# A change to a kernel

A Trainium2 kernel in raw Bass. Each change is traced through the code before it is run; then its result is given, and at the end why.

## The inputs

From the reference program:

~~~python
D_MODEL = 1024
BATCH = 1
SEQ = 512
DEPTH = 2
DEC_BATCH = 8
DEC_SEQ = 8
PAST_LEN = 2048
PAGE_SIZE = 128
N_HEADS = 16
HEAD_DIM = D_MODEL // N_HEADS
KV_HEADS = 2
GROUP = N_HEADS // KV_HEADS
IDX_HEADS = 8
IDX_DIM = 64
TOPK_MAX = 256
WINDOW = 128
N_BUCKETS = 32
MAX_DISTANCE = 128
D_FF = 2688
RMS_EPS = 1e-6
Q_BLOCK = 128
N_A_LAYERS = (DEPTH + 1) // 2
N_B_LAYERS = DEPTH // 2
QW = N_HEADS * HEAD_DIM
KVW = KV_HEADS * HEAD_DIM
A_SPLITS = (QW, QW + KVW, QW + 2 * KVW, QW + 2 * KVW + IDX_HEADS * IDX_DIM,
            QW + 2 * KVW + IDX_HEADS * IDX_DIM + IDX_DIM)
A_IN = A_SPLITS[-1] + IDX_HEADS
B_SPLITS = (QW, QW + KVW)
B_IN = QW + 2 * KVW
NEG = float(np.finfo(np.float32).min)
kernel_name = 'hybrid_dsa_swa_macaron_step'
_drawn_inputs = setup_inputs
def setup_inputs(seed: int = 0) -> dict:
    key = jax.random.key(seed)
    ks = jax.random.split(key, 18)
    n_pages = PAST_LEN // PAGE_SIZE
    n_pool = (5 * DEC_BATCH * n_pages) // 4
    def nrm(k, shape, scale=1.0):
        return jax.random.normal(k, shape, jnp.float32) * scale
    page_table = jax.random.permutation(ks[5], n_pool)[:DEC_BATCH * n_pages].reshape(DEC_BATCH, n_pages).astype(jnp.int32)
    return {
        'x_prompt': nrm(ks[0], (BATCH, SEQ, D_MODEL)),
        'x_sample': nrm(ks[1], (DEC_BATCH, DEC_SEQ, D_MODEL)),
        'cache_kv': nrm(ks[2], (N_A_LAYERS, n_pool, PAGE_SIZE, 2, KV_HEADS, HEAD_DIM)),
        'cache_idx': nrm(ks[3], (N_A_LAYERS, n_pool, PAGE_SIZE, IDX_DIM)),
        'state_win_kv': nrm(ks[4], (N_B_LAYERS, DEC_BATCH, WINDOW, 2, KV_HEADS, HEAD_DIM)),
        'page_table': page_table,
        'rel_bias': nrm(ks[6], (N_BUCKETS, N_HEADS), 0.5),
        'ffn_norm': 1.0 + nrm(ks[7], (DEPTH, 2, D_MODEL), 0.1),
        'ffn_w_gate': nrm(ks[8], (DEPTH, 2, D_MODEL, D_FF), D_MODEL ** -0.5),
        'ffn_w_up': nrm(ks[9], (DEPTH, 2, D_MODEL, D_FF), D_MODEL ** -0.5),
        'ffn_w_down': nrm(ks[10], (DEPTH, 2, D_FF, D_MODEL), D_FF ** -0.5),
        'mix_norm': 1.0 + nrm(ks[11], (DEPTH, D_MODEL), 0.1),
        'a_w_in': nrm(ks[12], (N_A_LAYERS, D_MODEL, A_IN), D_MODEL ** -0.5),
        'a_w_out': nrm(ks[13], (N_A_LAYERS, QW, D_MODEL), QW ** -0.5),
        'b_w_in': nrm(ks[14], (N_B_LAYERS, D_MODEL, B_IN), D_MODEL ** -0.5),
        'b_w_out': nrm(ks[15], (N_B_LAYERS, QW, D_MODEL), QW ** -0.5),
        'b_sinks': nrm(ks[16], (N_B_LAYERS, N_HEADS)),
        'final_norm': 1.0 + nrm(ks[17], (D_MODEL,), 0.1),
    }
def setup_inputs(seed=0):
    import zlib
    import numpy as np
    out = dict(_drawn_inputs(seed))
    spreads = {}
    factors = {'b_sinks': 5.248}
    for name, (base, spread) in spreads.items():
        noise = np.random.default_rng([zlib.crc32(name.encode()), seed]).standard_normal(out[name].shape)
        drawn = base * np.exp(spread * noise) if base else spread * noise
        out[name] = jnp.asarray(drawn.astype(out[name].dtype))
    for name, factor in factors.items():
        out[name] = (out[name] * factor).astype(out[name].dtype)
    return out
~~~

## The kernel

This version passes the check below. Parts that the changes do not touch are left out, as marked.

~~~python
import math
from contextlib import ExitStack
import concourse.bass as bass
import numpy as np
from concourse import mybir
F32 = mybir.dt.float32
F32R = mybir.dt.float32r
BF16 = mybir.dt.bfloat16
ALU = mybir.AluOpType
ACT = mybir.ActivationFunctionType
AX = mybir.AxisListType.X
P = 128
D = 1024
ND = D // P
SEQ = 512
NQT = SEQ // P
NB, NT = 8, 8
NS = NB * NT
TOK = SEQ + NS
HALF = TOK // 2
NTT = -(-TOK // P)
FF = 2688
NF = FF // P
HEADS, HD, KVH = 16, 64, 2
GRP = HEADS // KVH
IH, IDIM = 8, 64
# ... lines 27 to 38 left out
NBUCK, MAXD = 32, 128
GW = 3 * P
SKEW = HEADS * GW
# ... lines 42 to 44 left out
RING = 3
DB = NF // RING
GU_CHUNKS, DN_CHUNKS = 2 * NF, ND * RING
A_CHUNKS, B_CHUNKS = 1 + IH // 2 + 2 + GRP, 2 + GRP
def layout():
    at, chunk, acc, event = {}, 0, 0, 1
    for name, chunks, accs, events in (
# ... lines 52 to 55 left out
        chunk, acc, event = chunk + chunks, acc + accs, event + events
    return at
class Steps:
    def __init__(self, eng, sem):
        self.eng, self.sem, self.n, self.i, self.per = eng, sem, 0, None, 0
    def mark(self, ins):
        ins.then_inc(self.sem, 1)
        self.n += 1
    def settle(self):
        self.eng.wait_ge(self.sem, self.n if self.i is None else self.i * self.per + self.n)
# ... lines 66 to 69 left out
        self.i, self.per, self.first = i, per, self.n
# ... lines 71 to 161 left out
def bass_hybrid_step(nc, io):
    at = layout()
    ctx = ExitStack()
    with ctx:
        def sb(c, name, shape, dt=F32):
            return c.enter_context(nc.sbuf_tensor(name, shape, dt))
        def sem(name):
            return ctx.enter_context(nc.semaphore(name))
        X = sb(ctx, "X", [P, ND, TOK])
        XH = sb(ctx, "XH", [P, ND, TOK], F32R)
        XL = sb(ctx, "XL", [P, ND, TOK], F32R)
# ... lines 173 to 175 left out
        ssum = sb(ctx, "ssum", [P, TOK])
        sq = sb(ctx, "sq", [P, TOK])
        ident = sb(ctx, "ident", [P, P])
        identb = sb(ctx, "identb", [P, P], BF16)
        ones = sb(ctx, "ones", [P, P])
        gains = sb(ctx, "gains", [P, 7 * ND])
        warm = sb(ctx, "warm", [P, 4])
        with ExitStack() as c:
            GH = sb(c, "GH", [P, NF, TOK], F32R)
            GL = sb(c, "GL", [P, NF, TOK], F32R)
            gs = sb(c, "gs", [P, 2, TOK])
            us = sb(c, "us", [P, TOK])
        with ExitStack() as c:
            xtok = sb(c, "xtok", [P, NTT, D])
            grows = sb(c, "grows", [7 * ND, P])
            tabx = sb(c, "tabx", [NBUCK + 1, HEADS])
            coef = sb(c, "coef", [NBUCK + 1, GW])
            gvec = sb(c, "gvec", [HEADS, GW])
        mixers = {L: mixer_memory(sb, L) for L in "AB"}
        psum = ctx.enter_context(nc.psum_tensor("psum", [P, 8, SEQ], F32))
        bank = [psum[:, k, :] for k in range(8)]
# ... lines 197 to 208 stand in the diff
        gain_ps, gain_set, g_ps, g_set, g_out = (sem("gain_ps"), sem("gain_set"), sem("g_ps"), sem("g_set"),
                                                 sem("g_out"))
        identb_in, kscr_in = sem("identb_in"), sem("kscr_in")
# ... lines 212 to 217 stand in the diff
            "kict_ps", "kic_set", "dots_ps", "r_set", "r_usedS", "r_usedP", "s_evac", "kvt_ps", "kvt_sb",
            "vnew_ps", "vnew_sb", "qbd_set", "pmask_set", "maskS_set", "selb_in", "qk_ps", "nm_set", "p_set",
            "pt_ps", "pt_evac", "pv_ps", "es_in", "es_set", "o_evac", "ot_ps", "ot_evac", "kv_in", "kv_in0",
            "kv_in1", "kv_in2", "ktS_ps", "ktS_evac", "qkS_ps", "nmS_set", "psS_set", "ptS_ps", "ptS_evac",
            "ptnS_evac", "pvS_ps", "esS_in", "esS_set", "osS_set", "otS_ps", "otS_evac", "cm_used")} for L in "AB"}
        MS["A"].update({k: sem(k + "A") for k in ("lists_set", "lists_in")})
        def used(n):
            return n + 1 + RING
        def over(name):
            n = dict(ffn=GU_CHUNKS + DN_CHUNKS, inA=A_CHUNKS, inB=B_CHUNKS, out=ND)
            return used(at[name][0] + n[name if name in n else name[:3]] - 1)
        def gh_base(name):
            return NF * int(name[3]) + 1
        norm_of = {0: 0, 1: 4, 2: 1, 3: 2, 4: 5, 5: 3}
        STAT = PS[3]
        def halves(ap):
            return ap.rearrange("p (h t) -> p h t", h=2)
        def gain(n, d):
            return gains[:, n * ND + d:n * ND + d + 1]
        def acc(k):
            return PS[k % RING][:, :, 0:HALF]
        block = ctx.enter_context(nc.Block())
        @block.sync
        def _(sp):
            def chunk(n, i, per, parts):
                s = n % RING
                sp.wait_ge(w_split, n + 1 + per * i)
                for dst, src in parts(WST[s]):
                    sp.dma_start(dst, src).then_inc(stage_in[s], 16)
            def cols(w, c0, width=P):
                v = w.rearrange("(b p) n -> p b n", p=P)
                def parts(st):
                    d = st[:, 0:ND * width].rearrange("p (b c) -> p b c", b=ND)
                    return [(d[h * 64:h * 64 + 64], v[h * 64:h * 64 + 64, :, bass.ds(c0, width)]) for h in range(2)]
                return parts
            def cols_of_group(w, g):
                v = w.rearrange("(b p) n -> p b n", p=P)
                def parts(st):
                    d = st[:, :].rearrange("p (b n c) -> p b n c", b=ND, n=KVH)
                    return [(d[:, :, n], v[:, :, (n * GRP + g) * HD:(n * GRP + g + 1) * HD]) for n in range(KVH)]
                return parts
            def ffn(name, l, s):
# ... lines 260 to 269 stand in the diff
                v = wd.rearrange("(q b p) n -> q p b n", q=RING, p=P)
                with sp.Fori(0, ND) as i:
                    for q in range(RING):
                        def parts(st):
                            d = st[:, 0:DB * P].rearrange("p (b c) -> p b c", b=DB)
                            return [(d[h * 64:h * 64 + 64], v[q, h * 64:h * 64 + 64, :, bass.ds(i * P, P)])
                                    for h in range(2)]
                        chunk(n0 + GU_CHUNKS + q, i, RING, parts)
            def project_out(name, w, first, last):
                n0 = at[name][0]
# ... lines 280 to 294 left out
            def kist(b):
                ms = MS["A"]
                if b == 0:
                    sp.wait_ge(kscr_in, 16 * NB * NPG)
                if b < 2:
                    sp.wait_ge(w_used, over("ffn0"))
                else:
                    sp.wait_ge(ms["kict_ps"], 2 * (b - 1))
                sp.dma_start(mixers["A"]["kist"][:, b % 2],
                             kscr[b * NPG:(b + 1) * NPG, :].rearrange("j (k d) -> k j d", d=IDIM))\
                  .then_inc(ms[f"kist_in{b % 2}"], 16)
            def kv_pages(b):
                ms = MS["A"]
                if b == 0:
                    sp.wait_ge(ms["pmask_set"], NQT - 1)
                elif b == 1:
                    sp.wait_ge(ms["ot_evac"], 2 * NQT)
                elif b == 2:
                    sp.wait_ge(ms["maskS_set"], 1)
                else:
                    sp.wait_ge(ms["pvS_ps"], b - KV_SLOTS + 1)
                for j, page in enumerate(pages_of(b)):
# ... lines 317 to 322 stand in the diff
            o_qi = QW + 2 * KVW
            todo = [cols(w, o_qi + IH * IDIM, IDIM + IH)] + [cols(w, o_qi + c * P) for c in range(IH // 2)]
            todo += [cols(w, QW), cols(w, QW + KVW)] + [cols_of_group(w, g) for g in range(GRP)]
            for c, parts in enumerate(todo):
                chunk(n0 + c, 0, 0, parts)
# ... lines 328 to 330 left out
            project_out("outA", io["a_w_out"][0], 0, RING)
            for b in range(NB):
                kv_pages(b)
            project_out("outA", io["a_w_out"][0], RING, ND)
# ... lines 335 to 343 left out
        def _(pool):
            pool.memset(warm[:, 0:1], 0.0).then_inc(w_split, RING)
            pool.memset(warm[:, 1:2], 0.0).then_inc(w_used, RING)
            pool.memset(warm[:, 2:3], 0.0).then_inc(acc_evac, RING)
            pool.memset(warm[:, 3:4], 0.0).then_inc(gh_ready, 1)
            pool.dma_start(identb[:, :], io["c_ident"]).then_inc(identb_in, 16)
            def split(n, i, per, width):
                s = n % RING
                k = 0 if i is None else per * i
                pool.wait_ge(stage_in[s], 32 * (n // RING + 1) + (0 if i is None else 32 * (per // RING) * i))
                pool.wait_ge(w_used, n + 1 + k)
                if i is not None:
                    pool.sem_inc(carried, 1)
                nc.gpsimd.tensor_copy(WSP[s][:, 0, 0:width], WST[s][:, 0:width]).then_inc(w_hi, 1)
                pool.wait_ge(w_hi, n + 1 + k)
                nc.gpsimd.tensor_tensor(WSP[s][:, 1, 0:width], WST[s][:, 0:width],
                                        WSP[s][:, 0, 0:width].bitcast(F32), ALU.subtract).then_inc(w_split, 1)
            def ffn(name):
                n0 = at[name][0]
# ... lines 363 to 369 left out
            pool.wait_ge(w_used, over("ffn0"))
# ... lines 371 to 376 left out
            for dst, src in ((slice(0, NS), slice(NS, P)), (slice(NS, P), slice(0, NS))):
                pool.dma_start(lists[dst, 1, :], lists[src, 0, :]).then_inc(MS["A"]["lists_in"], 16)
# ... lines 379 to 384 left out
            for t in range(ND):
                split(at["outB"][0] + t, None, 0, ND * P)
            ffn("ffn3")
        @block.tensor
        def _(pe):
            mm = nc.tensor.matmul
            def mm3(out, slot, b, width, H, L, first, last):
                w = WSP[slot]
                for k, (part, x) in enumerate(((0, H), (0, L), (1, H))):
                    for h in range(2):
# ... lines 395 to 417 stand in the diff
                pe.wait_ge(acc_evac, aend - 1 + RING)
                with pe.Fori(0, ND // 2) as i:
                    for j in range(2):
                        pe.wait_ge(x_upd, 8 * e + j - 1 + 2 * i)
                        for q in range(RING):
                            n = n0 + GU_CHUNKS + j * RING + q
                            pe.wait_ge(w_split, n + 1 + RING + 2 * RING * i)
                            pe.wait_ge(gh_ready, gh_base(name) + DB * (q + 1))
                            for b in range(DB):
                                ins = mm3(acc(aend + j), n % RING, b, P, GH[:, q * DB + b, :], GL[:, q * DB + b, :],
                                          q == 0 and b == 0, q == RING - 1 and b == DB - 1)
                            ins.then_inc(w_used, 1)
            def project_out(name, aend):
                n0, _, e = at[name]
                for t in range(ND):
                    n = n0 + t
                    if t > 1:
                        pe.wait_ge(x_upd, 8 * e + t - 1)
# ... lines 436 to 441 stand in the diff
                for t in range(NTT):
                    w = min(P, TOK - t * P)
                    if t > 1:
                        pe.wait_ge(ms["kvt_sb"], t - 1)
                    bk = bank[6 + t % 2]
                    nc.tensor.transpose(bk[0:w, 0:P], m["kT"][:, t * P:t * P + w], ident[:, :])
                    nc.tensor.transpose(bk[0:w, P:2 * P], m["vT"][:, t * P:t * P + w], ident[:, :])\
                        .then_inc(ms["kvt_ps"], 1)
                for h in range(2):
                    pe.wait_ge(ms["kvt_sb"], NTT - 1 + h)
                    bk = bank[6 + (NTT + h) % 2]
# ... lines 453 to 457 left out
            def prompt_attention(L, m, ms, aend):
                units = [(i, g) for i in range(NQT) for g in range(GRP)]
                pe.wait_ge(acc_evac, aend + RING)
                pe.wait_ge(ms["kvt_sb"], NTT)
# ... lines 462 to 511 left out
            def paged_sample_attention(m, ms):
# ... lines 513 to 567 left out
                def outputs_transposed(b):
                    pe.wait_ge(ms["osS_set"], b + 1)
                    nc.tensor.transpose(bank[7][:, P:2 * P], m["os"][:, :], ident[:, :]).then_inc(ms["otS_ps"], 1)
# ... lines 571 to 625 left out
            def indexer(m, ms, a0):
# ... lines 627 to 630 left out
                pe.wait_ge(acc_evac, a0 + 3 + RING)
# ... lines 632 to 663 left out
                for i in range(1, NQT):
                    for h in range(IH):
                        pe.wait_ge(ms["r_set"], u - 1)
                        s = slice(h % 2 * IDIM, (h % 2 + 1) * IDIM)
                        mm(bank[6 + u % 2][:, 0:(i + 1) * P], m["qiT"][s, h // 2, i * P:(i + 1) * P],
                           m["kiT"][s, 0:(i + 1) * P], start=True, stop=True).then_inc(ms["dots_ps"], 1)
                        u += 1
                pe.wait_ge(ms["r_set"], u)
            pe.wait_ge(const_in, 16 * N_CONST)
            pe.wait_ge(ones_set, 1)
# ... lines 674 to 696 stand in the diff
                            if b:
                                pe.wait_ge(ms["kic_set"], 2 * b - 1 + h)
                            for k in range(4):
                                ins = nc.tensor.transpose(
                                    bank[6 + h][:, k * P:(k + 1) * P],
                                    m["kist"][:, b % 2, 8 * h + 2 * k:8 * h + 2 * k + 2, :], ident[:, :])
                            ins.then_inc(ms["kict_ps"], 1)
            pe.wait_ge(ms["kic_set"], 2 * NB)
            for t in range(NTT):
                w = min(P, TOK - t * P)
                nc.tensor.transpose(bank[6][0:w, t * 72:t * 72 + IDIM], m["kiT"][0:IDIM, t * P:t * P + w],
                                    ident[0:IDIM, 0:IDIM])
                ins = nc.tensor.transpose(bank[6][0:w, t * 72 + IDIM:(t + 1) * 72],
# ... lines 710 to 715 left out
            indexer(m, ms, a0)
            c = 1 + IH // 2
            pe.wait_ge(ms["s_evac"], 5)
            for c in range(c, c + 3):
                project(n0 + c, a0 + c, None, 0, P)
            mixer_new_rows(m, ms, a0 + c, 6)
            for c in range(c + 1, A_CHUNKS):
                project(n0 + c, a0 + c, None, 0, P)
            aend = a0 + A_CHUNKS
            prompt_attention("A", m, ms, aend)
            paged_sample_attention(m, ms)
            project_out("outA", aend)
            ffn("ffn1")
# ... lines 729 to 739 stand in the diff
            aend = a0 + B_CHUNKS
            prompt_attention("B", m, ms, aend)
            window_sample_attention(m, ms)
            project_out("outB", aend)
            ffn("ffn3")
            pe.wait_ge(x_upd, 8 * 7)
            statistics(6)
            for t in range(NTT):
                w = min(P, TOK - t * P)
                for h in range(2):
# ... lines 750 to 753 left out
                    for c in range(4):
                        ins = nc.tensor.transpose(PS[k % 3][0:w, 0, c * P:(c + 1) * P], X[:, 4 * h + c, t * P:t * P + w],
                                                  ident[:, :])
                    ins.then_inc(fin_ps, 1)
        @block.scalar
# ... lines 759 to 778 stand in the diff
            def ffn(name):
                n0, a0, e = at[name]
                root(e - 1)
                with act.Fori(0, NF // RING) as i:
                    for j in range(RING):
                        act.wait_ge(acc_evac, RING + a0 + 2 * j + 1 + 2 * RING * i)
                        fn(gs[:, j % 2, :], gs[:, j % 2, :], ACT.Silu).then_inc(silu_done, 1)
            def copy_rows(m, ms, L):
                for t in range(NTT):
                    w = min(P, TOK - t * P)
                    act.wait_ge(ms["kvt_ps"], t + 1)
                    fn(m["kvtok"][0:w, t, :], bank[6 + t % 2][0:w, 0:2 * KVW], ACT.Copy).then_inc(ms["kvt_sb"], 1)
                for h in range(2):
                    act.wait_ge(ms["vnew_ps"], h + 1)
                    fn(m["vnew"][:, 4 * h:4 * h + 4, :],
                       bank[6 + (NTT + h) % 2][0:NT, :].rearrange("t (b c) -> t b c", b=4), ACT.Copy)\
# ... lines 795 to 801 stand in the diff
                for h in range(HEADS):
                    act.dma_start(m["biasS"][h * NT:(h + 1) * NT, :],
                                  bass.AP(tensor=gscr, offset=h * GW + P - 1, ap=[[SKEW, NT], [1, NEAR]]))\
                        .then_inc(ms["strip_in"], 16)
            def prompt_attention(L, m, ms):
# ... lines 807 to 818 left out
                for u, (i, g) in enumerate(units):
# ... lines 820 to 828 left out
                    if L == "B" and g == GRP - 1:
                        act.wait_ge(ms["es_in"], i + 1)
                        fn(m["es"][:, :, :], m["es"][:, :, :], ACT.Exp).then_inc(ms["es_set"], 1)
# ... lines 832 to 855 left out
            def window_sample_attention(m, ms):
                for half in range(2):
                    act.wait_ge(ms["ktS_ps"], half + 1)
                    fn(m["KT"][:, half * HALF_B:(half + 1) * HALF_B, :].rearrange("p b k -> p (b k)"),
                       bank[3 + half][:, :], ACT.Copy).then_inc(ms["ktS_evac"], 1)
                for k, group in enumerate(LOGIT_GROUPS):
                    act.wait_ge(ms["nmS_set"], k + 1)
                    for c, b in enumerate(group):
                        fn(m["ps"][:, b, :], bank[k][:, c * NEAR:(c + 1) * NEAR], ACT.Exp,
                           bias=m["nmS"][:, b:b + 1], accum_out=m["rsS"][:, b:b + 1]).then_inc(ms["psS_set"], 1)
                act.wait_ge(ms["esS_in"], 1)
                fn(m["esS"][:, :], m["esS"][:, :], ACT.Exp).then_inc(ms["esS_set"], 1)
                for half in range(2):
# ... lines 869 to 879 stand in the diff
                act.dma_start(xtok[0:src.shape[0], t, :], src).then_inc(x_in, 16)
            act.wait_ge(gain_ps, 1)
            fn(gains[:, :], bank[6][:, 0:7 * ND], ACT.Copy).then_inc(gain_set, 1)
# ... lines 883 to 895 stand in the diff
            for name, key in (("pairm", "c_pairm"), ("cmask", "c_cmask"), ("rep", "c_rep"), ("tailm", "c_tailm")):
                dst = m[name]
                dst = dst.rearrange("p a b -> p (a b)") if name == "pairm" else dst[:, :]
                act.dma_start(dst, io[key]).then_inc(ms["mix_in"], 16)
            root(1)
            for b in range(NB):
                for h in range(2):
                    act.wait_ge(ms["kict_ps"], 2 * b + h + 1)
                    fn(m["kic"][:, b, 4 * h:4 * h + 4, :].rearrange("p a b -> p (a b)"), bank[6 + h][:, :], ACT.Copy)\
                        .then_inc(ms["kic_set"], 1)
            act.wait_ge(ms["kiw_ps"], 1)
            kw = IDIM + IH
            fn(m["kiw"][:, 0:NQT, :].rearrange("p a b -> p (a b)"), bank[6][:, 0:NQT * kw], ACT.Copy)
            fn(m["kiw"][0:NS, NQT, :], bank[6][0:NS, NQT * kw:NTT * kw], ACT.Copy).then_inc(ms["kiw_sb"], 1)
            act.wait_ge(ms["kiw_sb"], 1)
            act.dma_start(io["new_idx_prompt"][0, 0].rearrange("(t p) d -> p t d", p=P),
                          m["kiw"][:, 0:NQT, 0:IDIM]).then_inc(kiw_out, 16)
# ... lines 913 to 915 left out
            for u in range(nS + (NQT - 1) * IH):
# ... lines 917 to 921 left out
                w = (NT if u >= nS - NB // 2 else SEQ) if u < nS else ((u - nS) // IH + 2) * P
                fn(m["r"][:, u % 2, 0:w], bank[6 + u % 2][:, 0:w], ACT.Relu, scale=IDIM ** -0.5)\
                    .then_inc(ms["r_set"], 1)
            copy_rows(m, ms, "A")
            act.dma_start(io["new_kv_prompt"][0, 0].rearrange("(t p) s n d -> p t (s n d)", p=P),
                          m["kvtok"][:, 0:NQT, :]).then_inc(kv_out, 16)
            act.dma_start(io["new_kv_sample"][0].rearrange("b t s n d -> (b t) (s n d)"), m["kvtok"][0:NS, NQT, :])\
                .then_inc(kv_out, 16)
            act.wait_ge(ms["r_usedP"], (NQT - 1) * IH)
            act.wait_ge(ms["cm_used"], NQT - 1)
            act.wait_ge(kiw_out, 32)
            attention_loads(m, ms)
# ... lines 934 to 940 stand in the diff
            update(4)
            m, ms = mixers["B"], MS["B"]
            act.wait_ge(w_used, over("ffn2"))
            act.wait_ge(gh_ready, gh_base("ffn3"))
            act.dma_start(m["kv"][:, :, :], io["state_win_kv"][0].rearrange("b k s n d -> k b (s n d)"))\
                .then_inc(ms["kv_in"], 16)
            act.dma_start(io["new_win_sample"][0, :, 0:P - NT].rearrange("b k s n d -> b (k s n d)"),
                          io["state_win_kv"][0, :, NT:P].rearrange("b k s n d -> b (k s n d)")).then_inc(kv_out, 16)
            sinks, last = io["b_sinks"][0], io["rel_bias"][NBUCK - 1]
            for dst, src in ((m["wm"][:, :], io["c_wmask"]), (m["wmS"][:, :], io["c_wmaskS"])):
                act.dma_start(dst, src).then_inc(ms["mix_in"], 16)
            with nc.allow_non_contiguous_dma(reason="16 numbers, spread over the rows of the heads"):
                for row, wide, tall in ((sinks, m["nsink"], m["nsinkS"][:, :]), (last, m["es"], m["esS"][:, 0:1])):
                    act.dma_start(wide.rearrange("p n g -> p (n g)"),
                                  bass.AP(tensor=row.tensor, offset=row.offset, ap=[[0, P], [1, HEADS]]))\
                        .then_inc(ms["mix_in"], 16)
                    act.dma_start(tall, bass.AP(tensor=row.tensor, offset=row.offset,
                                                ap=[[1, HEADS], [0, NT], [1, 1]])).then_inc(ms["mix_in"], 16)
# ... lines 959 to 961 left out
            act.dma_start(io["new_win_prompt"][0, 0].rearrange("k s n d -> k (s n d)"), m["kvtok"][:, NQT - 1, :])\
                .then_inc(kv_out, 16)
            act.dma_start(io["new_win_sample"][0, :, P - NT:P].rearrange("b k s n d -> b k (s n d)"),
                          m["kvtok"][0:NS, NQT, :]).then_inc(kv_out, 16)
# ... lines 966 to 972 stand in the diff
            for t in range(NTT):
                w = min(P, TOK - t * P)
                for h in range(2):
                    k = 2 * t + h
                    act.wait_ge(fin_ps, k + 1)
                    fn(xtok[0:w, t, h * SEQ:(h + 1) * SEQ], PS[k % 3][0:w, 0, :], ACT.Copy).then_inc(fin_sb, 1)
                act.wait_ge(fin_sb, 2 * t + 2)
                dst = io["y_prompt"][0, t * P:(t + 1) * P, :] if t < NQT else \
                    io["y_sample"].rearrange("b t d -> (b t) d")
                act.dma_start(dst, xtok[0:w, t, :]).then_inc(y_out, 16)
            act.wait_ge(y_out, 16 * NTT)
        @block.vector
# ... lines 985 to 1019 stand in the diff
                dve.wait_ge(rstd_done, e + 1)
            def ffn(name):
                n0, a0, e = at[name]
                rms(e - 1)
                with dve.Fori(0, NF // RING) as i:
                    steps.loop(i, 2 * RING)
                    for j in range(RING):
                        k = 2 * RING * i
                        a, n = a0 + 2 * j, n0 + 2 * j
                        g = gs[:, j % 2, :]
                        dve.wait_ge(w_used, used(n) + k)
                        tt(halves(g), acc(a), halves(rstd[:, :]), ALU.mult).then_inc(acc_evac, 1)
                        dve.wait_ge(w_used, used(n + 1) + k)
                        dve.wait_ge(gh_ready, gh_base(name) + j + RING * i)
                        tt(halves(us[:, :]), acc(a + 1), halves(rstd[:, :]), ALU.mult).then_inc(acc_evac, 1)
# ... lines 1035 to 1039 left out
                        tt(GL[:, f, :].rearrange("p a t -> p (a t)"), us[:, :],
                           GH[:, f, :].rearrange("p a t -> p (a t)").bitcast(F32), ALU.subtract).then_inc(gh_ready, 1)
                steps.end(NF // RING)
                dve.wait_ge(gh_ready, gh_base(name) + NF)
                update(e, 0.5, a0 + GU_CHUNKS, lambda d: used(n0 + GU_CHUNKS + RING * d + RING - 1))
            def project(n, a, outs):
                dve.wait_ge(w_used, used(n))
                for k, (rows, dst, factor) in enumerate(outs):
                    src, r = acc(a)[rows], halves(rstd[rows, :])
                    if factor == 1.0:
                        ins = tt(halves(dst), src, r, ALU.mult)
                    else:
                        ins = stt(halves(dst), src, factor, r, ALU.mult, ALU.mult)
                ins.then_inc(acc_evac, 1)
            def block_diagonal(m, ms, aend):
                steps.done(nc.vector.memset(m["qbd"][:, :, :], 0.0))
                dve.wait_ge(acc_evac, aend + RING)
                for n in range(KVH):
                    h = slice(n * HD, (n + 1) * HD)
                    dst = m["qbd"][h].rearrange("p b (n g t) -> p n g b t", n=KVH, g=GRP)[:, n]
                    ins = nc.vector.tensor_copy(dst, m["qT"][h, :, SEQ:TOK].rearrange("p g (b t) -> p g b t", b=NB))
                ins.then_inc(ms["qbd_set"], 1)
            def select(scores, mask, done):
                ts(mask, scores, TAKEN / 2, MASK, ALU.is_gt, ALU.mult).then_inc(done, 1)
            def prompt_attention(L, m, ms, between, after):
                units = [(i, g) for i in range(NQT) for g in range(GRP)]
                def finish(i):
# ... lines 1067 to 1077 left out
                    for h in range(2):
                        dve.wait_ge(ms["ot_ps"], 2 * i + h + 1)
                        s = (slice(0, P), slice(4 * h, 4 * h + 4), slice(i * P, (i + 1) * P))
                        src = bank[4 + h].rearrange("p (g t) -> p g t", g=4)
                        steps.done(nc.vector.tensor_copy(XH[s], src))
                        tt(XL[s], src, XH[s].bitcast(F32), ALU.subtract).then_inc(ms["ot_evac"], 1)
                for u, (i, g) in enumerate(units):
# ... lines 1085 to 1097 left out
                    if L == "B" and g == GRP - 1:
# ... lines 1099 to 1101 left out
                        tt(m["es"][:, :, :], m["nm"][:, i], m["nsink"][:, :, :], ALU.subtract).then_inc(ms["es_in"], 1)
# ... lines 1103 to 1106 left out
            def paged_sample_attention(m, ms):
# ... lines 1108 to 1127 left out
                for b in range(NB):
# ... lines 1129 to 1147 left out
                    ts(m["os"][:, :], bank[7][:, 0:P], ri, None, ALU.mult).then_inc(ms["osS_set"], 1)
                outputs(NB - 1)
            def window_sample_attention(m, ms):
                for k, group in enumerate(LOGIT_GROUPS):
# ... lines 1152 to 1157 left out
                    tt(nm, nm, m["nsinkS"][:, :].to_broadcast([P, n]), ALU.min).then_inc(ms["nmS_set"], 1)
# ... lines 1159 to 1168 left out
                for half in range(2):
                    dve.wait_ge(ms["pvS_ps"], half + 1)
                    of = slice(half * HALF_B, (half + 1) * HALF_B)
                    tt(m["os"][:, of, :], bank[(4, 0)[half]].rearrange("p (b d) -> p b d", b=HALF_B),
                       m["riS"][:, of].unsqueeze(2).to_broadcast([P, HALF_B, P]), ALU.mult).then_inc(ms["osS_set"], 1)
                for half in range(2):
                    dve.wait_ge(ms["otS_ps"], half + 1)
                    part = []
                    for n in range(KVH):
                        h = slice(n * HD, (n + 1) * HD)
                        src = bank[1 + half][h, :].rearrange("p (b c) -> p b c", b=HALF_B)[:, :, n * HD:(n + 1) * HD]
                        t0 = SEQ + half * HALF_B * NT
                        high, low = (Z[h, 0:GRP, t0:t0 + HALF_B * NT].rearrange("p g (b t) -> p g b t", b=HALF_B)
                                     for Z in (XH, XL))
                        part.append((src.rearrange("p b (g t) -> p g b t", g=GRP), high, low))
                    for src, high, low in part:
                        steps.mark(nc.vector.tensor_copy(high, src))
                    steps.settle()
                    for src, high, low in part:
                        ins = tt(low, src, high.bitcast(F32), ALU.subtract)
                    ins.then_inc(ms["otS_evac"], 1)
# ... lines 1190 to 1196 stand in the diff
            rms(e - 1)
            lo, hi, both = slice(0, IDIM), slice(IDIM, 2 * IDIM), slice(0, P)
            wi = slice(IDIM, IDIM + IH)
            project(n0, a0, [(lo, m["kiT"][lo, :], 1.0), (lo, m["kiT"][hi, :], 1.0), (wi, sq[wi, :], 1.0)])
            for c in range(IH // 2):
                project(n0 + 1 + c, a0 + 1 + c, [(both, m["qiT"][:, c, :], 1.0)])
            dve.wait_ge(acc_evac, a0 + 1 + IH // 2 + RING)
            for src in range(2):
                for dst in range(2):
                    s, d = slice(src * 64, src * 64 + 64), slice(dst * 64, dst * 64 + 64)
                    for c in range(IH // 2):
                        ins = nc.vector.tensor_copy(m["qiS"][d, :, 2 * c + src, :],
                                                    m["qiT"][s, c, SEQ:TOK].rearrange("p (b t) -> p b t", b=NB))
# ... lines 1210 to 1222 left out
            for k in range(5):
# ... lines 1224 to 1229 left out
                else:
                    tt(scs[NS:P, SEGK:SEGW], bk[NS:P, 0:NT], m["tailm"][NS:P, :], ALU.add).then_inc(ms["s_evac"], 1)
            def sample_step(k):
                top = m["lists"][:, 0, k // 2 * 8:k // 2 * 8 + 8]
                src = m["scw"] if k > 1 else scs
# ... lines 1235 to 1272 left out
            def strips(i):
                if i == 0:
                    dve.wait_ge(ms["strip_in"], 16 * (1 + HEADS))
            def selections(u):
# ... lines 1277 to 1300 left out
                if u == sample_units[-1]:
                    dve.sem_inc(ms["lists_set"], 1)
# ... lines 1303 to 1333 left out
            def sample_mask():
                steps.done(stt(scw, rank, need, scw, ALU.is_le, ALU.mult))
                steps.done(stt(scw, scs[:, :], top, scw, ALU.is_le, ALU.subtract))
                ts(m["maskS"][:, :], scw, MASK, None, ALU.mult).then_inc(ms["maskS_set"], 1)
# ... lines 1338 to 1348 left out
            n0, a0, e = at["inB"]
# ... lines 1350 to 1356 left out
            dve.wait_ge(ms["strip_in"], 16 * (1 + HEADS))
# ... lines 1358 to 1370 left out
            for d in range(ND):
                stt(X[:, d, :], X[:, d, :], gain(6, d), rstd[:, :], ALU.mult, ALU.mult).then_inc(fin_x, 1)
# ... lines 1373 to 1376 left out
HALF_B = NB // 2
# ... lines 1378 to 1391 left out
def constants():
    p, c = np.arange(P)[:, None], np.arange(P)[None, :]
    coef = np.zeros((NBUCK + 1, GW), np.float32)
# ... lines 1395 to 1432 left out
def kernel(**inputs):
# ... lines 1434 to 1436 left out
    arrays, io = {}, {}
    given = {name: np.ascontiguousarray(a) for name, a in inputs.items()}
    given.update(constants())
    for name, a in given.items():
        arrays[f"in_{name}"] = a
        io[name] = nc.dram_tensor(f"in_{name}", a.shape, mybir.dt.from_np(a.dtype), kind="ExternalInput").ap()
    for name, shape in _OUTS:
        io[name] = nc.dram_tensor(f"out_{name}", shape, F32, kind="ExternalOutput").ap()
# ... lines 1445 to 1447 left out
~~~

## The check

Each version is built for the chip and then run in the instruction-level simulator with its race detector on. The run must end, and the outputs must be finite and agree with the reference within bounds. A version can fail by a data race, a semaphore race, a deadlock, NaN or inf, wrong values, a read of memory that it has not written, or a refusal by the build. The simulator fills memory that was never written with NaN and refuses most reads of bytes that still belong to an earlier tile. The race detector takes semaphore waits and drains, with what follows from them, as order. Queue order serves between TensorE's matmuls and transposes, except in the row-tile case below; on another engine it does not order a compute instruction's write after an earlier compute instruction's read, whatever the distance. It also counts as data races, when nothing orders them, two engines on one PSUM bank and 32-partition quadrant, reads included; two matmuls from different row tiles of one tiling mode into one bank and quadrant; and two Pool instructions in which different Q7 cores both read or both write the same 16 partitions, the cores being counted from each operand's start partition. A wait on an engine's compute instruction covers its earlier compute instructions. Most reads of SBUF or PSUM bytes last written under another tensor's name are refused, padding included.

## Change 1, to the kernel above

~~~diff
--- before.py
+++ after.py
@@ -197,12 +197,13 @@
         PS = [psum[:, 2 * k:2 * k + 2, :] for k in range(4)]
         sample_logits = psum[:, 0:5, :].rearrange("p k c -> p (k c)")
         gscr = nc.dram_tensor("gscr", [P * (SKEW + 1)], F32, kind="Internal")
+        gsrc = nc.dram_tensor("gsrc", [HEADS, GW], F32, kind="Internal").ap()
         kscr = nc.dram_tensor("kscr", [NB * NPG, PAGE * IDIM], F32, kind="Internal").ap()
         stage_in = [sem(f"stage_in{s}") for s in range(RING)]
         w_hi, w_split, w_used = sem("w_hi"), sem("w_split"), sem("w_used")
         acc_evac = sem("acc_evac")
         silu_done, gh_ready = sem("silu_done"), sem("gh_ready")
-        x_upd, sq_done, ssum_done = sem("x_upd"), sem("sq_done"), sem("ssum_done")
+        x_upd, sq_done, sq_used = sem("x_upd"), sem("sq_done"), sem("sq_used")
         xh_done, xl_done = sem("xh_done"), sem("xl_done")
         stat_done, var_done, sd_done, rstd_done = sem("stat_done"), sem("var_done"), sem("sd_done"), sem("rstd_done")
         const_in, x_in, ones_set, xt_done = sem("const_in"), sem("x_in"), sem("ones_set"), sem("xt_done")
@@ -212,6 +213,7 @@
         fin_x, fin_ps, fin_sb = sem("fin_x"), sem("fin_ps"), sem("fin_sb")
         kiw_out, kv_out, y_out = sem("kiw_out"), sem("kv_out"), sem("y_out")
         carried = sem("carried")
+        out_read = sem("out_read")
         dve_step, act_step = sem("dve_step"), sem("act_step")
         MS = {L: {k: sem(k + L) for k in (
             "mix_in", "strip_in", "kiw_ps", "kiw_sb", "rep_ps", "wbl_set", "qis_set", "kist_in0", "kist_in1",
@@ -260,10 +262,10 @@
                 n0 = at[name][0]
                 wg, wu, wd = io["ffn_w_gate"][l, s], io["ffn_w_up"][l, s], io["ffn_w_down"][l, s]
                 with sp.Fori(0, NF // RING) as i:
+                    for j in range(2 * RING):
+                        chunk(n0 + j, i, 2 * RING, cols((wg, wu)[j % 2], (i * RING + j // 2) * P))
                     if name == "ffn0":
                         gather_keys(i)
-                    for j in range(2 * RING):
-                        chunk(n0 + j, i, 2 * RING, cols((wg, wu)[j % 2], (i * RING + j // 2) * P))
                 if name == "ffn0":
                     for b in range(NF // RING, NB):
                         gather_keys(b)
@@ -317,6 +319,12 @@
                     sp.dma_start(mixers["A"][f"kv{b % KV_SLOTS}"][:, j:j + 1, :],
                                  io["cache_kv"][0, bass.ds(page, 1)].rearrange("a k s n d -> k a (s n d)"))\
                       .then_inc(ms[f"kv_in{b % KV_SLOTS}"], 16)
+            for dst, src in ((grows[0:4 * ND, :], io["ffn_norm"].rearrange(
+                    "l s (d p) -> (l s d) p", p=P)), (grows[4 * ND:6 * ND, :], io["mix_norm"].rearrange(
+                    "l (d p) -> (l d) p", p=P)), (grows[6 * ND:7 * ND, :], io["final_norm"].rearrange(
+                    "(d p) -> d p", p=P)), (tabx[0:NBUCK, :], io["rel_bias"]), (coef[:, :], io["c_coef"])):
+                sp.dma_start(dst, src).then_inc(const_in, 16)
+            sp.wait_ge(x_in, 16 * (NTT - 2))
             ffn("ffn0", 0, 0)
             w = io["a_w_in"][0]
             n0 = at["inA"][0]
@@ -395,23 +403,38 @@
                         ins = mm(out[0:width, h, :], w[:, part, b * width:(b + 1) * width],
                                  x[:, h * HALF:(h + 1) * HALF], start=first and k == 0, stop=last and k == 2)
                 return ins
+            def square_sums(d):
+                pe.wait_ge(sq_done, d + 1)
+                for h in range(2):
+                    ins = mm(STAT[:, h, 0:HALF], ones[:, :], sq[:, h * HALF:(h + 1) * HALF], start=d == 0,
+                             stop=d == ND - 1)
+                return ins
             def statistics(e):
-                pe.wait_ge(ssum_done, 8 * e + 8)
+                if e == 0:
+                    square_sums(ND - 1).then_inc(stat_done, 1)
+                    return
+                pe.wait_ge(sq_used, 8 * e + 8)
                 for h in range(2):
                     ins = mm(STAT[:, h, 0:HALF], ones[:, :], ssum[:, h * HALF:(h + 1) * HALF], start=True, stop=True)
                 ins.then_inc(stat_done, 1)
-            def project(n, a, i, per, width):
+            def project(n, a, i, per, width, fresh=None):
                 k = 0 if i is None else per * i
                 pe.wait_ge(w_split, n + 1 + RING + k)
                 pe.wait_ge(acc_evac, a + 1 + k)
+                if fresh is not None:
+                    pe.wait_ge(x_upd, 8 * fresh - 1)
                 for b in range(ND):
+                    if fresh is not None:
+                        pe.wait_ge(xl_done, 8 * (fresh - 1) + b + 1)
                     ins = mm3(acc(a), n % RING, b, width, XH[:, b, :], XL[:, b, :], b == 0, b == ND - 1)
                 ins.then_inc(w_used, 1)
             def ffn(name):
                 n0, a0, e = at[name]
-                pe.wait_ge(xl_done, 8 * e)
-                statistics(e - 1)
-                with pe.Fori(0, NF // RING) as i:
+                for j in range(2 * RING):
+                    project(n0 + j, a0 + j, None, 0, P, e if j == 0 else None)
+                    if j == 0:
+                        statistics(e - 1)
+                with pe.Fori(1, NF // RING) as i:
                     for j in range(2 * RING):
                         project(n0 + j, a0 + j, i, 2 * RING, P)
                 aend = a0 + GU_CHUNKS
@@ -436,6 +459,8 @@
                     pe.wait_ge(w_split, n + 1 + RING)
                     for b in range(ND):
                         ins = mm3(acc(aend + t % 2), n % RING, b, P, XH[:, b, :], XL[:, b, :], b == 0, b == ND - 1)
+                        if t == ND - 1 and b < ND - 1:
+                            ins.then_inc(out_read, 1)
                     ins.then_inc(w_used, 1)
             def mixer_new_rows(m, ms, a, first_bank):
                 pe.wait_ge(acc_evac, a + RING)
@@ -674,23 +699,29 @@
             nc.tensor.transpose(bank[6][:, 0:7 * ND], grows[:, :], ident[0:7 * ND, 0:7 * ND]).then_inc(gain_ps, 1)
             mm(bank[7][0:HEADS, 0:GW], tabx[:, :], coef[:, :], start=True, stop=True).then_inc(g_ps, 1)
             pe.wait_ge(x_in, 16 * NTT)
+            pe.wait_ge(gain_set, 1)
+            pe.wait_ge(g_set, 1)
             for d in range(ND):
                 if d > 2:
                     pe.wait_ge(x_upd, d - 2)
+                if d > 1:
+                    square_sums(d - 2).then_inc(sq_used, 1)
                 for t in range(NTT):
                     w = min(P, TOK - t * P)
                     ins = nc.tensor.transpose(PS[d % RING][:, t // 4, t % 4 * P:t % 4 * P + w],
                                               xtok[0:w, t, d * P:(d + 1) * P], ident[0:w, 0:w])
                 ins.then_inc(xt_done, 1)
+            square_sums(ND - 2).then_inc(sq_used, 1)
             ffn("ffn0")
             m, ms = mixers["A"], MS["A"]
             n0, a0, e = at["inA"]
-            pe.wait_ge(xl_done, 8 * e)
-            statistics(e - 1)
-            pe.wait_ge(rstd_done, e)
             for c in range(1 + IH // 2):
-                project(n0 + c, a0 + c, None, 0, IDIM + IH if c == 0 else P)
-                if c:
+                project(n0 + c, a0 + c, None, 0, IDIM + IH if c == 0 else P, None if c else e)
+                if c == 0:
+                    statistics(e - 1)
+                else:
+                    if c == 1:
+                        pe.wait_ge(rstd_done, e)
                     for b in (2 * c - 2, 2 * c - 1):
                         pe.wait_ge(ms[f"kist_in{b % 2}"], 16 * (b // 2 + 1))
                         for h in range(2):
@@ -729,11 +760,11 @@
             ffn("ffn2")
             m, ms = mixers["B"], MS["B"]
             n0, a0, e = at["inB"]
-            pe.wait_ge(xl_done, 8 * e)
-            statistics(e - 1)
+            for c in range(3):
+                project(n0 + c, a0 + c, None, 0, P, None if c else e)
+                if c == 0:
+                    statistics(e - 1)
             pe.wait_ge(rstd_done, e)
-            for c in range(3):
-                project(n0 + c, a0 + c, None, 0, P)
             mixer_new_rows(m, ms, a0 + c, 6)
             for c in range(c + 1, B_CHUNKS):
                 project(n0 + c, a0 + c, None, 0, P)
@@ -759,20 +790,24 @@
         def _(act):
             fn = nc.scalar.activation
             steps = Steps(act, act_step)
-            def update(e, deferred=False):
+            def update(e, layer=None):
                 def high(d):
                     fn(XH[:, d, :], X[:, d, :], ACT.Copy, scale=gain(norm_of[e], d)).then_inc(xh_done, 1)
+                def square(d):
+                    if e or d:
+                        act.wait_ge(sq_used, 8 * e + d)
+                    fn(sq[:, :], X[:, d, :], ACT.Square).then_inc(sq_done, 1)
                 for d in range(ND):
+                    if layer is not None and d == ND - 1:
+                        for c in range(ND - 1):
+                            act.wait_ge(out_read, (ND - 1) * layer + c + 1)
+                            high(c)
                     act.wait_ge(x_upd, 8 * e + d + 1)
-                    if e or d:
-                        act.wait_ge(ssum_done, 8 * e + d)
-                    fn(sq[:, :], X[:, d, :], ACT.Square).then_inc(sq_done, 1)
-                    if e in norm_of and not deferred:
+                    if layer is not None and d == ND - 1:
+                        act.wait_ge(w_used, over({2: "outA", 5: "outB"}[e]))
+                    if e in norm_of and (layer is None or d == ND - 1):
                         high(d)
-                if deferred:
-                    act.wait_ge(w_used, over({2: "outA", 5: "outB"}[e]))
-                    for d in range(ND):
-                        high(d)
+                    square(d)
             def root(e):
                 act.wait_ge(var_done, e + 1)
                 fn(rstd[:, :], rstd[:, :], ACT.Sqrt).then_inc(sd_done, 1)
@@ -795,7 +830,7 @@
                         .then_inc(ms["vnew_sb"], 1)
                 act.wait_ge(ms["kvt_sb"], NTT)
             def attention_loads(m, ms):
-                act.wait_ge(g_out, 16)
+                act.wait_ge(g_out, 32)
                 act.dma_start(m["strip"].rearrange("p n g x -> p (n g) x"),
                               bass.AP(tensor=gscr, offset=P - 1, ap=[[SKEW, P], [GW, HEADS], [1, 2 * P]]))\
                     .then_inc(ms["strip_in"], 16)
@@ -869,11 +904,7 @@
                     act.wait_ge(ms["ptS_ps"], half + 1)
                     fn(m["ptsn"][:, half * HALF_B:(half + 1) * HALF_B, :].rearrange("p b k -> p (b k)"),
                        bank[(7, 3)[half]][0:NT, :], ACT.Copy).then_inc(ms["ptnS_evac"], 1)
-            for dst, src in ((ident[:, :], io["c_ident"]), (grows[0:4 * ND, :], io["ffn_norm"].rearrange(
-                    "l s (d p) -> (l s d) p", p=P)), (grows[4 * ND:6 * ND, :], io["mix_norm"].rearrange(
-                    "l (d p) -> (l d) p", p=P)), (grows[6 * ND:7 * ND, :], io["final_norm"].rearrange(
-                    "(d p) -> d p", p=P)), (tabx[0:NBUCK, :], io["rel_bias"]), (coef[:, :], io["c_coef"])):
-                act.dma_start(dst, src).then_inc(const_in, 16)
+            act.dma_start(ident[:, :], io["c_ident"]).then_inc(const_in, 16)
             for t in range(NTT):
                 src = io["x_prompt"][0, t * P:(t + 1) * P, :] if t < NQT else \
                     io["x_sample"].rearrange("b t d -> (b t) d")
@@ -883,13 +914,14 @@
             act.wait_ge(g_ps, 1)
             fn(gvec[:, :], bank[7][0:HEADS, 0:GW], ACT.Copy).then_inc(g_set, 1)
             act.wait_ge(g_set, 1)
-            act.dma_start(bass.AP(tensor=gscr, offset=0, ap=[[GW, HEADS], [SKEW + 1, P], [1, GW]]),
-                          gvec[:, :].unsqueeze(1).to_broadcast([HEADS, P, GW])).then_inc(g_out, 16)
+            act.dma_start(gsrc[:, :], gvec[:, :]).then_inc(g_out, 16)
             act.wait_ge(gain_set, 1)
             update(0)
             act.wait_ge(g_out, 16)
             ffn("ffn0")
             update(1)
+            act.dma_start(bass.AP(tensor=gscr, offset=0, ap=[[GW, HEADS], [SKEW + 1, P], [1, GW]]),
+                          gsrc.unsqueeze(1).to_broadcast([HEADS, P, GW])).then_inc(g_out, 16)
             m, ms = mixers["A"], MS["A"]
             act.wait_ge(w_used, over("ffn0"))
             act.wait_ge(gh_ready, gh_base("ffn1"))
@@ -934,7 +966,7 @@
             prompt_attention("A", m, ms)
             paged_sample_attention(m, ms)
             act.wait_ge(kv_out, 32)
-            update(2, deferred=True)
+            update(2, layer=0)
             ffn("ffn1")
             update(3)
             ffn("ffn2")
@@ -966,7 +998,7 @@
             prompt_attention("B", m, ms)
             window_sample_attention(m, ms)
             act.wait_ge(kv_out, 16 * 5)
-            update(5, deferred=True)
+            update(5, layer=1)
             ffn("ffn3")
             update(6)
             root(6)
@@ -985,35 +1017,42 @@
         def _(dve):
             tt, stt, ts = nc.vector.tensor_tensor, nc.vector.scalar_tensor_tensor, nc.vector.tensor_scalar
             steps = Steps(dve, dve_step)
-            def update(e, scale=1.0, aend=0, used_at=None, deferred=False):
-                def low(d):
-                    dve.wait_ge(xh_done, 8 * e + d + 1)
-                    stt(XL[:, d, :], X[:, d, :], gain(norm_of[e], d), XH[:, d, :].bitcast(F32), ALU.mult, ALU.subtract)\
-                        .then_inc(xl_done, 1)
-                def rest(d):
+            def low(e, d):
+                dve.wait_ge(xh_done, 8 * e + d + 1)
+                stt(XL[:, d, :], X[:, d, :], gain(norm_of[e], d), XH[:, d, :].bitcast(F32), ALU.mult, ALU.subtract)\
+                    .then_inc(xl_done, 1)
+            def load_x():
+                for d in range(ND):
+                    dve.wait_ge(xt_done, d + 1)
+                    nc.vector.tensor_copy(X[:, d, 0:SEQ], PS[d % RING][:, 0, :])
+                    nc.vector.tensor_copy(X[:, d, SEQ:TOK], PS[d % RING][:, 1, 0:NS]).then_inc(x_upd, 1)
+                    if d:
+                        low(0, d - 1)
+                low(0, ND - 1)
+            def update(e, scale, aend, used_at, deferred=False):
+                def add_squares(d):
                     dve.wait_ge(sq_done, 8 * e + d + 1)
                     if d == 0:
-                        nc.vector.tensor_copy(ssum[:, :], sq[:, :]).then_inc(ssum_done, 1)
+                        nc.vector.tensor_copy(ssum[:, :], sq[:, :]).then_inc(sq_used, 1)
                     else:
-                        dve.wait_ge(ssum_done, 8 * e + d)
-                        tt(ssum[:, :], ssum[:, :], sq[:, :], ALU.add).then_inc(ssum_done, 1)
-                    if e in norm_of and not deferred:
-                        low(d)
+                        dve.wait_ge(sq_used, 8 * e + d)
+                        tt(ssum[:, :], ssum[:, :], sq[:, :], ALU.add).then_inc(sq_used, 1)
                 for d in range(ND):
-                    if e == 0:
-                        dve.wait_ge(xt_done, d + 1)
-                        nc.vector.tensor_copy(X[:, d, 0:SEQ], PS[d % RING][:, 0, :])
-                        nc.vector.tensor_copy(X[:, d, SEQ:TOK], PS[d % RING][:, 1, 0:NS]).then_inc(x_upd, 1)
-                    else:
-                        dve.wait_ge(w_used, used_at(d))
-                        stt(halves(X[:, d, :]), acc(aend + d % 2), scale, halves(X[:, d, :]), ALU.mult, ALU.add)\
-                            .then_inc(x_upd, 1)
-                    rest(d)
-                if deferred:
-                    for d in range(ND):
-                        low(d)
+                    if deferred and d == ND - 1:
+                        for c in range(ND - 2):
+                            low(e, c)
+                    dve.wait_ge(w_used, used_at(d))
+                    stt(halves(X[:, d, :]), acc(aend + d % 2), scale, halves(X[:, d, :]), ALU.mult, ALU.add)\
+                        .then_inc(x_upd, 1)
+                    if e in norm_of and deferred and d == ND - 1:
+                        low(e, d - 1)
+                    if e in norm_of and (not deferred or d == ND - 1):
+                        low(e, d)
+                    add_squares(d)
             def rms(e):
                 dve.wait_ge(stat_done, e + 1)
+                if e == 0:
+                    dve.sem_inc(sq_used, 1)
                 ts(halves(rstd[:, :]), STAT[:, :, 0:HALF], 1.0 / D, EPS, ALU.mult, ALU.add).then_inc(var_done, 1)
                 dve.wait_ge(sd_done, e + 1)
                 nc.vector.reciprocal(rstd[:, :], rstd[:, :]).then_inc(rstd_done, 1)
@@ -1190,7 +1229,7 @@
             nc.vector.memset(tabx[NBUCK:NBUCK + 1, :], MASK)
             nc.vector.memset(ones[:, :], 1.0).then_inc(ones_set, 1)
             dve.wait_ge(gain_set, 1)
-            update(0)
+            load_x()
             ffn("ffn0")
             m, ms = mixers["A"], MS["A"]
             n0, a0, e = at["inA"]
~~~

### Trace

**Step 1. The diff, hunk by hunk.**
- Memory and semaphores: DRAM `gsrc` [16, 384] is added; `ssum_done` becomes `sq_used`; `out_read` is new.
- SP `ffn`: chunk DMAs now precede `gather_keys(i)`.
- SP start: five constant loads move here (`grows`, `tabx`, `coef`, `const_in`), and `sp.wait_ge(x_in, 16 * (NTT - 2))` is new.
- PE helpers: `square_sums` accumulates in STAT (banks 6, 7); `project` gains `fresh`; `ffn` peels trip 0.
- PE `project_out`: `out_read` is incremented at t = 7.
- PE start: waits on `gain_set` and `g_set`; square sums sit between the transposes.
- PE inA and inB: statistics move after the first projection.
- ACT `update`: high before square; split deferred highs.
- ACT bias: `attention_loads` waits `g_out` 32; only `ident` stays on ACT; `gvec` goes to `gsrc`, then to `gscr`.
- DVE: `load_x`, new `update`, and a `sem_inc` in `rms(0)`.

**Step 2. Does the opening pipeline of squares deadlock or race?**
PE trip 2 runs `square_sums(0)`, needing `sq_done` 1. ACT squares d=0 after `x_upd` 1, with no other wait. `sq_used` becomes 1, which permits ACT's square 1. Trip 3 needs `sq_done` 2 and gives `sq_used` 2. Trip 7 needs `sq_done` 6 and gives 6. After the loop `square_sums(6)` gives 7, and square 7 waits on exactly 7. DVE's `low(0, d - 1)` in trip d needs `xh_done` d. ACT's high d-1 comes after square d-2, whose demand `sq_used` d-2 was supplied in PE trip d-1. No cycle exists.

`sq` is one buffer, and each rewrite waits for the matmul that read it. Both operands are SBUF fp32, and 288 columns fit a bank.

**Step 3. Are banks 6 and 7 free, and is the accumulation intact?**
The gain transpose fills bank 6 and the bias matmul bank 7. ACT reads them and raises `gain_set` and `g_set`, which PE now awaits before its first square sum. The group starts at d=0 and stops at d=7. The transposes and `project` j=0 between use `PS[0..2]`, banks 0 to 5. The Trainium skill's page on PSUM says a first matmul clears only its own bank and quadrants, so the open sums survive.

**Step 4. Is `sq_used` one consistent count?**
PE gives 1 to 7. `square_sums(7)` raises `stat_done`, DVE waits `stat_done` 1, then `dve.sem_inc(sq_used, 1)` gives 8. ACT's update 1 waits 8 for its first square, so the last PE read precedes it. DVE then counts 9 to 16, and `statistics(1)` waits 16. The two engines' increments are ordered through `stat_done`. `ssum` is not read for e=0, so leaving it unwritten there is harmless. DVE's next rewrite of `X` also follows ACT's squares of e=0 through `sq_done`, PE and `stat_done`.

**Step 5. Can the first fresh projection overwrite an accumulator still being read?**
For ffn0, fresh is 1: the wait is `x_upd` 7. Accumulator 0 is `PS[0]`, last used by transpose d=6, whose copies make `x_upd` 7. j=1 uses `PS[1]`, used by d=7; by then PE has waited `xl_done` 8, and `low(0, 7)` follows that copy on DVE.

Later, down projections use `aend` and `aend + 1` without `acc_evac` increments. With `aend = a0 + GU_CHUNKS` and the next `a0` equal to it by those counts (the layout lines are left out), d=6 occupies the reused pair. `8 * fresh - 1` covers it, and `xl_done` covers d=7 before the second projection.

**Step 6. Peeled loop, and statistics placed later.**
Trip 0 uses n0..n0+5; the loop i=1..6 adds 6i, so the last is n0+41. That is 42 chunks, equal to `GU_CHUNKS`. j=3 waits for DVE to evacuate j=0, which needs `rstd`, whose statistics were issued after j=0: no deadlock.
In inA the `rstd_done` wait stands in c=1 before the banks 6/7 key transposes. In inB it stands before `mixer_new_rows`. STAT is therefore read before reuse.

**Step 7. Deferred updates: does ACT overwrite attention outputs in XH early?**
At t=7 each block b=0..6 ends with `out_read`. Layer 0 awaits 1..7 and layer 1 awaits 8..14, and `high(c)` follows the wait of c. `low(e, c)` waits `xh_done`, so XL inherits that order. Block 7 waits for `over("outA")` or `over("outB")`.
DVE issues lows 0..5 before its d=7 sum; ACT's highs 0..6 need only sums through d=6. PE's t=7 needs `x_upd` 8e+6. Low 6 and low 7 follow. XL is complete, in order, without a cycle.

**Step 8. The bias through `gsrc`.**
ACT awaits `g_set`, writes `gsrc`, and awaits `g_out` 16 before ffn0. DVE's writes into the reused scratch follow `sd_done` from `root(0)`, so `gvec` has been read. The broadcast from `gsrc` starts after that wait, its destination pattern is the former one, and strips await the full 32. No first read is unwritten.

**Step 9. The moved constant loads.**
One load on ACT and five on SP still total six increments of 16, the former number. PE awaits `16 * N_CONST`, the whole count, so mixing two queues is harmless. DVE's memset of `tabx` row 32 is disjoint from rows 0..31. The body of `gather_keys` is left out; its move adds no printed wait.

**Step 10. What does the new SP wait count?**
NTT = ceil(576/128) = 5. ACT issues five loads of `xtok`, each `.then_inc(x_in, 16)`, with no wait between them. The total is 80. SP waits for `16 * (NTT - 2)` = 48.

Is 48 reached by three particular loads? The Trainium skill's page on DMA says that completion is not FIFO per issuing engine, and that DMAs sharing one semaphore in flight can fill each other's count. Loads 0, 1, 2 can supply 48; so can 0, 1, 4, or partial contributions of all five. The last load has 64 rows and can land before an earlier one.

Does a line make it unique? PE's `x_in` wait is for 80, unique but on another engine. SP's weight chunks read none of `xtok`, so values are safe and the wait only paces the queue. The semaphore condition is nonetheless of the refused kind: a wait that different increments can meet. The DMA waits printed elsewhere take full totals, or all that was issued before them (`g_out` 16, `kv_out` 32), or use a semaphore per slot (`stage_in{s}`, `kist_in{b % 2}`).

**Step 11. Weighing.**
The data paths, PSUM banks and counts close. The remaining fault is the partial wait at 48 of 80 over five unordered loads, met at the start of SP's stream on every schedule. It harms no data, so a detector that takes one queue's DMAs as ordered would let it pass; that is the main doubt. The forecast is a semaphore race on `x_in`. If it does pass, the riskiest access is `high(c)` over XH during the last output projection, closed by `act.wait_ge(out_read, (ND - 1) * layer + c + 1)`.

Verdict before the run: it fails with a semaphore race (chance of passing: 42 in 100).

### Result

The version failed with a semaphore race.

~~~text
SemaphoreRace: SP (I-59) waits for semaphore $119 x_in >= 48, which can be met by Activation (I-12001) (incremented it to 16), Activation (I-12002) (incremented it to 32), Activation (I-12003) (incremented it to 48) and also by Activation (I-12003) (incremented it to 48), Activation (I-12004) (incremented it to 64), Activation (I-12005) (incremented it to 80): on hardware the wait may pass after either.
~~~

## Trying a fix

Step 10 found it: SP (I-59) is `sp.wait_ge(x_in, 16 * (NTT - 2))`, 48, met by loads I-12001 to I-12003 or with I-12003 to I-12005 landing. A repair can take a count only all five supply: 80, without another semaphore.

~~~diff
--- before.py
+++ after.py
@@ -325,5 +325,5 @@
                     "(d p) -> d p", p=P)), (tabx[0:NBUCK, :], io["rel_bias"]), (coef[:, :], io["c_coef"])):
                 sp.dma_start(dst, src).then_inc(const_in, 16)
-            sp.wait_ge(x_in, 16 * (NTT - 2))
+            sp.wait_ge(x_in, 16 * NTT)
             ffn("ffn0", 0, 0)
             w = io["a_w_in"][0]
~~~

All five `xtok` loads must finish to reach 80, and PE already waits for that same total. ACT issues them without waiting for SP, and SP issues its five constant loads before its wait, so no cycle arises. The weight stream is still paced behind the inputs. The main risk is a second fault hidden by this early stop, in the mixed `sq_used` count or the early `high(c)` writes; both close on the printed lines. Chance of passing: 80 in 100.

The patched version passed the check.

The pass confirms that a wait for all five loads closes the race, and no second fault showed; the patched version was not run on a chip. It cures the fault: 80 cannot be reached without every load. The pacing stays but is tighter: the first weight chunk is now issued only after all five tile loads have landed, where the change let it be issued while some of them, no particular ones, were still in flight. The printed lines show no other place to mend.

## Why change 1 failed

The deciding rule is that a wait's value has to be reachable by one set of increments only. Its ground is the Trainium skill's page on DMA: completion is not FIFO per issuing engine, and DMAs in flight on one semaphore can fill each other's count. Before the change the only printed wait on `x_in` was PE's, for the total.

A chip would likely give the same outputs: no printed SP line reads `xtok`.

The trace in hindsight. Step 10 decided it: a wait for part of a count that five loads share, with no wait between them.

Step 7 holds. Before highs 0 to 6 ACT has waited for `x_upd` 8e + 7, the sum of d=6, and in `square(6)` for `sq_used` 8e + 6, which DVE issues before that sum.

Step 11's doubt, that one queue's DMAs might count as ordered, is settled by the message. The patched version passed with all the other lines of the change in place, which supports the steps that found them sound.

Step 5 leaned on the left-out layout lines and said so. Step 9's "the whole count" rests on `N_CONST`, whose value is not printed.

To carry over. When a change adds a wait on a semaphore that several DMAs in flight share, check that each increment which its value does not count is ordered after the wait, or after the increments that the value does count. Loads that are issued with no wait between them have no such order, so there only their total will do, even when the wait is meant only for pacing.
